# A change to a kernel

A Trainium2 kernel in raw Bass. Each change is traced through the code before it is run; then its result is given, and at the end why.

## The inputs

From the reference program:

~~~python
D_MODEL = 1024
BATCH = 1
SEQ = 1024
DEPTH = 1
DEC_BATCH = 8
DEC_SEQ = 1
PAST_LEN = 2048
PAGE_SIZE = 128
HEAD_DIM = 64
N_HEADS_SB = 8
SB_WIDTH = N_HEADS_SB * HEAD_DIM
SB_BLOCK = 128
SB_BIAS_INIT = -6.0
DIL_CONFIGS = ((128, 1), (512, 4), (2048, 16))
N_DIL_GROUPS = len(DIL_CONFIGS)
HEADS_PER_GROUP = 4
DIL_GROUP_WIDTH = HEADS_PER_GROUP * HEAD_DIM
DIL_WIDTH = N_DIL_GROUPS * DIL_GROUP_WIDTH
IN_SPLITS = (SB_WIDTH,) * 3 + (DIL_WIDTH,) * 3 + (D_MODEL,) * 2
IN_WIDTH = sum(IN_SPLITS)
ROPE_THETA = 10000.0
RMS_EPS = 1e-6
N_EXPERTS = 64
N_EXPERT_GROUPS = 8
TOPK_GROUPS = 4
TOP_K = 8
D_EXPERT = 256
D_SHARED = 256
ROUTED_SCALE = 2.5
MOE_BLOCK_PROMPT = 128
MOE_BLOCK_SAMPLE = 8
kernel_name = 'hybrid_stickbreak_dilated_moe_step'
F32 = jnp.float32
_drawn_inputs = setup_inputs
def setup_inputs(seed: int = 0) -> dict:
    key = jax.random.key(seed)
    ks = iter(jax.random.split(key, 32))
    def nrm(shape, scale=1.0):
        return jax.random.normal(next(ks), shape, jnp.float32) * scale
    def gain(shape):
        return 1.0 + nrm(shape, 0.02)
    n_pages = PAST_LEN // PAGE_SIZE
    n_used = DEC_BATCH * n_pages
    n_pool = n_used + max(1, n_used // 4)
    inp = {}
    inp['x_prompt'] = nrm((BATCH, SEQ, D_MODEL))
    inp['x_sample'] = nrm((DEC_BATCH, DEC_SEQ, D_MODEL))
    inp['cache_sb_kv'] = nrm((DEPTH, n_pool, PAGE_SIZE, 2, N_HEADS_SB, HEAD_DIM))
    inp['page_table'] = jax.random.permutation(next(ks), n_pool)[:n_used].reshape(DEC_BATCH, n_pages).astype(jnp.int32)
    for g, (win, _) in enumerate(DIL_CONFIGS):
        inp['cache_win%d_kv' % g] = nrm((DEPTH, DEC_BATCH, min(win, PAST_LEN), 2, HEADS_PER_GROUP, HEAD_DIM))
    inp['norm1_g'] = gain((DEPTH, D_MODEL))
    inp['w_in'] = nrm((DEPTH, D_MODEL, IN_WIDTH), D_MODEL ** -0.5)
    inp['qn_g'] = gain((DEPTH, HEAD_DIM))
    inp['kn_g'] = gain((DEPTH, HEAD_DIM))
    inp['sb_bias'] = SB_BIAS_INIT + nrm((DEPTH, N_HEADS_SB), 0.1)
    inp['w_br_a'] = nrm((DEPTH, SB_WIDTH, D_MODEL), SB_WIDTH ** -0.5)
    inp['w_br_b'] = nrm((DEPTH, DIL_GROUP_WIDTH, D_MODEL), DIL_GROUP_WIDTH ** -0.5)
    inp['w_out'] = nrm((DEPTH, D_MODEL, D_MODEL), D_MODEL ** -0.5)
    inp['norm2_g'] = gain((DEPTH, D_MODEL))
    inp['w_router'] = nrm((DEPTH, D_MODEL, N_EXPERTS), D_MODEL ** -0.5)
    inp['router_bias'] = nrm((DEPTH, N_EXPERTS), 0.01)
    inp['w_e_gate'] = nrm((DEPTH, N_EXPERTS, D_MODEL, D_EXPERT), D_MODEL ** -0.5)
    inp['w_e_up'] = nrm((DEPTH, N_EXPERTS, D_MODEL, D_EXPERT), D_MODEL ** -0.5)
    inp['w_e_down'] = nrm((DEPTH, N_EXPERTS, D_EXPERT, D_MODEL), D_EXPERT ** -0.5)
    inp['w_s_gate'] = nrm((DEPTH, D_MODEL, D_SHARED), D_MODEL ** -0.5)
    inp['w_s_up'] = nrm((DEPTH, D_MODEL, D_SHARED), D_MODEL ** -0.5)
    inp['w_s_down'] = nrm((DEPTH, D_SHARED, D_MODEL), D_SHARED ** -0.5)
    return inp
def setup_inputs(seed=0):
    import zlib
    import numpy as np
    out = dict(_drawn_inputs(seed))
    spreads = {}
    factors = {'qn_g': 3.554, 'kn_g': 3.178}
    for name, (base, spread) in spreads.items():
        noise = np.random.default_rng([zlib.crc32(name.encode()), seed]).standard_normal(out[name].shape)
        drawn = base * np.exp(spread * noise) if base else spread * noise
        out[name] = __import__('jax').numpy.asarray(drawn.astype(out[name].dtype))
    for name, factor in factors.items():
        out[name] = (out[name] * factor).astype(out[name].dtype)
    return out
~~~

## The kernel

This version passes the check below. Parts that the changes do not touch are left out, as marked.

~~~python
import math
from contextlib import ExitStack
import numpy as np
import concourse.bass as bass
from concourse import mybir
ALU = mybir.AluOpType
ACT = mybir.ActivationFunctionType
F32 = mybir.dt.float32
F32R = mybir.dt.float32r
I32 = mybir.dt.int32
AX_X = mybir.AxisListType.X
P = 128
D = 1024
S = 1024
NS = 8
T = S + NS
NT = S // P + 1
PAST = 2048
PAGE = 128
NPAGES = PAST // PAGE
HD = 64
SBH = 8
SBW = SBH * HD
# ... lines 24 to 26 left out
GH = 4
# ... lines 28 to 38 left out
NBLK = -(-((T * TOPK + E * (BLK - 1)) // BLK) // TURN) * TURN
SLOTS = NBLK * BLK
WHOLE = 4
SURE = T * TOPK // BLK // WHOLE * WHOLE
# ... lines 43 to 55 left out
def build(nc, a, o):
# ... lines 57 to 61 left out
    scratch = dict(
        ht=dram("ht_scratch", [P, KC * T]),
        samp=dram("samp_scratch", [NS, 3 * SBW + 3 * DW]),
        dv=dram("dv_scratch", [S, DW]),
        znew=dram("znew_scratch", [NS, NG * GH]),
        mde=dram("mde_scratch", [NS * NG * GH, 3]),
        od=dram("od_scratch", [NG, T, GW + 2 * GH]),
        x1=dram("x1_scratch", [T, D]),
        x2=dram("x2_scratch", [T, D]),
        h2=dram("h2_scratch", [T + 1, D]),
# ... lines 72 to 75 left out
    with ExitStack() as ctx:
# ... lines 77 to 89 left out
        with ExitStack() as attention:
            turned = attention.enter_context(nc.sbuf_tensor("turned", [P, 20, S], F32))
            phase_project(nc, a, o, scratch, ident, turned)
            oT = attention.enter_context(nc.sbuf_tensor("oT", [P, SBH // 2, T], F32))
            odT = attention.enter_context(nc.sbuf_tensor("odT", [P, GW // P, T], F32))
            phase_sample_window(nc, a, o, scratch, ident)
            phase_prompt_window(nc, a, o, scratch, ident, turned, odT)
            phase_stick(nc, a, o, scratch, turned, oT)
            nc.clear_and_free_semaphores(held)
            nc.all_engine_barrier()
            phase_gate(nc, a, o, scratch, turned, oT, odT)
# ... lines 101 to 105 left out
def phase_project(nc, a, o, sc, ident, turned):
# ... lines 107 to 113 left out
    with ExitStack() as ctx:
# ... lines 115 to 124 left out
        hT = sb("hT", [P, KC, T])
# ... lines 126 to 161 left out
        def stores(i):
# ... lines 163 to 170 left out
            if n >= 3:
                for half in range(items[i]["w"] // GW):
# ... lines 173 to 180 left out
                    w0 = r0 - (S - min(WIN[g], S))
# ... lines 182 to 186 left out
        with nc.Block() as block:
# ... lines 188 to 292 left out
            def _(dve):
# ... lines 294 to 308 left out
                    dve.scalar_tensor_tensor(h[:m, t % 2, :], xin[:m, t % 2, :], r, gain[:m, :], ALU.mult, ALU.mult).then_inc(h_ready, 1)
                for i in range(NI):
                    if not items[i]["normed"]:
                        continue
                    n, t = items[i]["n"], items[i]["t"]
                    m = rows_of(t)
                    x = stage[:m, i % NSTAGE, :]
                    xh = x.rearrange("p (h d) -> p h d", d=HD)
                    dve.wait_ge(sqr_ready, n_normed[i + 1])
                    dve.tensor_reduce(hss[:m, :], sqr[:m, :].rearrange("p (h d) -> p h d", d=HD), AX_X, ALU.add).then_inc(sqr_used, 1)
                    dve.wait_ge(hrms_ready, n_normed[i + 1])
                    chain(dve.reciprocal(hrs[:m, :], hrms[:m, :]))
                    chain(dve.tensor_tensor(xh, xh, hrs[:m, :].unsqueeze(2).broadcast_to([m, 8, HD]), ALU.mult))
                    chain(dve.tensor_tensor(x, x, qkgain[:m, n - 3, :], ALU.mult))
                    x4 = x.rearrange("p (h a d) -> p h a d", a=2, d=32)
                    A = ropeA[:m, :].rearrange("p (h a d) -> p h a d", a=2, d=32)
                    B = ropeB[:m, :].rearrange("p (h a d) -> p h a d", a=2, d=32)
                    c3 = cos[:m, t, :].unsqueeze(1).broadcast_to([m, 16, 32])
                    s3 = sin[:m, t, :].unsqueeze(1).broadcast_to([m, 8, 32])
                    dve.tensor_tensor(ropeA[:m, :].rearrange("p (h d) -> p h d", d=32), x.rearrange("p (h d) -> p h d", d=32), c3, ALU.mult)
                    dve.tensor_tensor(B[:, :, 0, :], x4[:, :, 1, :], s3, ALU.mult)
                    chain(dve.tensor_tensor(B[:, :, 1, :], x4[:, :, 0, :], s3, ALU.mult))
                    dve.tensor_tensor(x4[:, :, 0, :], A[:, :, 0, :], B[:, :, 0, :], ALU.subtract)
                    dve.tensor_tensor(x4[:, :, 1, :], A[:, :, 1, :], B[:, :, 1, :], ALU.add).then_inc(normed, 1)
            @block.tensor
            def _(pe):
                pe.wait_ge(consts_in, 28 * 16)
                for t in range(NT):
                    m = rows_of(t)
                    pe.wait_ge(h_ready, t + 1)
                    if t >= 2:
                        pe.wait_ge(hT_copied, t - 1)
                    hv = h[:m, t % 2, :].rearrange("p (q c) -> p c q", c=KC)
                    for c in range(KC):
                        last = pe.transpose(pT[:, 2 * (t % 2) + c // 4, (c % 4) * P:(c % 4) * P + m], hv[:, c, :], ident[:m, :m])
                    last.then_inc(hT_psum, 1)
                pe.wait_ge(hT_copied, NT)
                for i in range(NI + 2):
                    if i < NI:
                        n, t, w = items[i]["n"], items[i]["t"], items[i]["w"]
                        m = rows_of(t)
                        if t == 0:
                            pe.wait_ge(w_loaded[n % 2], 16 * (n // 2 + 1))
                        if i >= 4:
                            pe.wait_ge(stage_ready, i - 3)
                        for c in range(KC):
                            last = pe.matmul(pP[:m, i % 4, :w], hT[:, c, t * P:t * P + m], wbuf[:, n % 2, c, :w],
                                             start=(c == 0), stop=(c == KC - 1))
                        last.then_inc(p_ready, 1)
                    j = i - 2
                    if j >= 0 and items[j]["turned"]:
                        if items[j]["normed"]:
                            pe.wait_ge(normed, n_normed[j + 1])
                        else:
                            pe.wait_ge(stage_ready, j + 1)
                        if n_turned[j] >= 4:
                            pe.wait_ge(turn_copied, n_turned[j] - 3)
                        for c in range(4):
                            last = pe.transpose(pT[:, n_turned[j] % 4, c * P:(c + 1) * P],
                                                stage[:, j % NSTAGE, c * P:(c + 1) * P], ident[:, :])
                        last.then_inc(turn_psum, 1)
def phase_stick(nc, a, o, sc, turned, oT):
    QC = 512
    R = 2
    RZ = 3
    items = []
    for hp in range(SBH // 2):
        for c in range(S // QC):
            top = (c + 1) * QC // P - 1
            for kb in range(top, -1, -1):
                off = max(0, kb * P - c * QC)
                items.append(dict(hp=hp, c=c, kb=kb, off=off, first=kb == top, last=kb == 0, diag=kb * P >= c * QC,
                                  prev=min(QC, off + P) if kb * P >= c * QC else 0))
    NI = len(items)
    n_diag = [sum(x["diag"] for x in items[:i]) for i in range(NI + 1)]
    GP = 4
    NPC = NPAGES // GP
    NKB, NVB = 4, 5
    V_LAG = 7
    L = 5
# ... lines 389 to 395 stand in the diff
        return s if rest == 0 and 0 <= s < NS else None
    pool_kv = a["cache_sb_kv"][0].rearrange("n p a h d -> n p a (h d)")
    n_pool = pool_kv.shape[0]
    with ExitStack() as ctx:
        sb = lambda name, shape, dt=F32: ctx.enter_context(nc.sbuf_tensor(name, shape, dt))
        sem = sc["semaphore"]
        v = sb("v_rows", [P, S // P, SBW])
        bias = sb("bias", [P, SBH])
        ntri = sb("ntri", [P, P])
        nones = sb("nones", [P, P])
        before = sb("before", [P, P])
        low = sb("low", [P, R, 2, QC])
        soft = sb("soft", [P, R, 2, QC])
        later = sb("later", [P, 2, 2, QC])
        prob = sb("prob", [P, R, 2, QC])
        spare = turned[:, 8:, :].rearrange("p a b -> p (a b)")
        K1, Q1 = NKB * GP * SBW, (NKB * GP + 2) * SBW
        kbuf = spare[:, :K1].rearrange("p (n j d) -> p n j d", n=NKB, j=GP)
        q = spare[:, K1:Q1].rearrange("p (n d) -> p n d", n=2)
        prod = spare[:, Q1:Q1 + GP * SBW].rearrange("p (j d) -> p j d", j=GP)
        vbuf = sb("vbuf", [P, NVB, GP, SBW])
        pages = sb("pages", [1, NS * NPAGES], I32)
        s_z = sb("s_z", [P, 2, NPAGES, SBH])
        s_low = sb("s_low", [P, NPAGES, SBH])
        s_soft = sb("s_soft", [P, 2, NPAGES, SBH])
        s_logit = sb("s_logit", [P, NPAGES, SBH])
        s_prob = sb("s_prob", [P, 2, NPAGES, SBH])
        pZ = ctx.enter_context(nc.psum_tensor("pZ", [P, RZ, 2, QC], F32))
# ... lines 424 to 430 stand in the diff
        low_ready = sem("p_low_ready")
        exp_ready = sem("p_exp_ready")
        ln_ready = sem("p_ln_ready")
        soft_ready = sem("p_soft_ready")
        soft_masked = sem("p_soft_masked")
        later_ready = sem("p_later_ready")
        sums_ready = sem("p_sums_ready")
        prob_ready = sem("p_prob_ready")
        prob_masked = sem("p_prob_masked")
        pv_done = sem("p_pv_done")
        out_copied = sem("p_out_copied")
        pages_in = sem("s_pages_in")
        q_in = [sem(f"s_q_in{i}") for i in range(2)]
        k_in = [sem(f"s_k_in{i}") for i in range(NKB)]
        vs_in = [sem(f"s_v_in{i}") for i in range(NVB)]
        s_prod_ready = sem("s_prod_ready")
        s_score_ready = sem("s_score_ready")
        s_z_ready = sem("s_z_ready")
        s_low_ready = sem("s_low_ready")
        s_exp_ready = sem("s_exp_ready")
        s_ln_ready = sem("s_ln_ready")
        s_soft_ready = sem("s_soft_ready")
        s_sums_ready = sem("s_sums_ready")
        s_logit_ready = sem("s_logit_ready")
        s_prob_ready = sem("s_prob_ready")
        s_v_used = sem("s_v_used")
        s_out_copied = sem("s_out_copied")
        with nc.Block() as block:
            @block.sync
            def _(sp):
                sp.dma_start(pages[:, :], a["page_table"].rearrange("s (n a) -> a (s n)", a=1)).then_inc(pages_in, 16)
                sp.dma_start(bias[:, :], a["sb_bias"].broadcast_to([P, SBH])).then_inc(consts_in, 16)
                sp.dma_start(ntri[:, :], a["ntri"]).then_inc(consts_in, 16)
                sp.dma_start(nones[:, :], a["nones"]).then_inc(consts_in, 16)
                sp.dma_start(before[:, :], a["before"]).then_inc(consts_in, 16)
                sp.dma_start(v[:, :, :], o[2][0, 0, :, 1].rearrange("(t p) h d -> p t (h d)", p=P)).then_inc(v_in, 16)
                sp.wait_ge(pages_in, 16)
                for n in range(NS * NPC + V_LAG):
                    if n < NS * NPC:
                        s, c = divmod(n, NPC)
                        if c == 0:
                            if s >= 2:
                                sp.wait_ge(s_prod_ready, NPC * (s - 1))
                            sp.dma_start(q[:, s % 2, :], sc["samp"][s:s + 1, 0:SBW].broadcast_to([P, SBW])).then_inc(q_in[s % 2], 16)
                        if n >= NKB:
                            sp.wait_ge(s_prod_ready, n - NKB + 1)
                        for j in range(GP):
                            pg = sp.value_load(pages[0:1, n * GP + j:n * GP + j + 1], min_val=0, max_val=n_pool - 1)
                            sp.dma_start(kbuf[:, n % NKB, j, :], pool_kv[bass.ds(pg, 1), :, 0, :].rearrange("n p d -> (n p) d")).then_inc(k_in[n % NKB], 16)
                    m = n - V_LAG
                    if m >= 0:
                        if m >= NVB:
                            sp.wait_ge(s_v_used, m - NVB + 1)
                        for j in range(GP):
                            pg = sp.value_load(pages[0:1, m * GP + j:m * GP + j + 1], min_val=0, max_val=n_pool - 1)
                            sp.dma_start(vbuf[:, m % NVB, j, :], pool_kv[bass.ds(pg, 1), :, 1, :].rearrange("n p d -> (n p) d")).then_inc(vs_in[m % NVB], 16)
            @block.vector
            def _(dve):
                dve.wait_ge(consts_in, 64)
                for i in range(-1, TICKS):
                    j = i - 1
                    if 0 <= j < NI:
                        off, h = items[j]["off"], 2 * items[j]["hp"]
                        dve.wait_ge(ln_ready, j + 1)
                        if j >= R:
                            dve.wait_ge(sums_ready, j - R + 1)
                            dve.wait_ge(later_ready, j - R + 1)
                        for par in range(2):
                            last = dve.scalar_tensor_tensor(soft[:, j % R, par, off:], pZ[:, j % RZ, par, off:], bias[:, h + par:h + par + 1],
                                                            low[:, j % R, par, off:], ALU.add, ALU.max)
                        last.then_inc(soft_ready, 1)
                    j = i - 3
                    if 0 <= j < NI and items[j]["last"]:
                        it = items[j]
                        dve.wait_ge(pv_done, j + 1)
                        dve.tensor_copy(oT[:, it["hp"], it["c"] * QC:(it["c"] + 1) * QC], pO[:, :]).then_inc(out_copied, 1)
                    for c in range(NPC):
                        s = at(i, PRODUCT[c])
                        if s is not None:
                            n = s * NPC + c
                            if c == 0:
                                dve.wait_ge(q_in[s % 2], 16 * (s // 2 + 1))
                            dve.wait_ge(k_in[n % NKB], 16 * GP * (n // NKB + 1))
                            if n:
                                dve.wait_ge(s_score_ready, n)
                            dve.tensor_tensor(prod[:, :, :], kbuf[:, n % NKB], q[:, s % 2, :].unsqueeze(1).broadcast_to([P, GP, SBW]),
                                              ALU.mult).then_inc(s_prod_ready, 1)
                        s = at(i, SCORE[c])
                        if s is not None:
                            n = s * NPC + c
                            dve.wait_ge(s_prod_ready, n + 1)
                            if s >= 2:
                                dve.wait_ge(s_logit_ready, s - 1)
                            dve.tensor_reduce(s_z[:, s % 2, c * GP:(c + 1) * GP, :].rearrange("p a h -> p (a h)"),
                                              prod[:, :, :].rearrange("p a (h d) -> p (a h) d", d=HD), AX_X, ALU.add).then_inc(s_score_ready, 1)
                    s = at(i, LOW)
                    if s is not None:
                        z = s_z[:, s % 2, :, :]
                        dve.wait_ge(s_score_ready, NPC * (s + 1))
                        dve.tensor_tensor(z, z, bias[:, :].unsqueeze(1).broadcast_to([P, NPAGES, SBH]), ALU.add).then_inc(s_z_ready, 1)
                        dve.wait_ge(s_z_ready, s + 1)
                        if s:
                            dve.wait_ge(s_soft_ready, s)
                        dve.tensor_scalar(s_low[:, :, :], z, 30.0, None, ALU.min).then_inc(s_low_ready, 1)
                    s = at(i, SOFT)
                    if s is not None:
                        dve.wait_ge(s_ln_ready, s + 1)
                        if s >= 2:
                            dve.wait_ge(s_sums_ready, s - 1)
                        dve.tensor_tensor(s_soft[:, s % 2, :, :], s_low[:, :, :], s_z[:, s % 2, :, :], ALU.max).then_inc(s_soft_ready, 1)
                    s = at(i, LOGIT)
                    if s is not None:
                        dve.wait_ge(s_sums_ready, s + 1)
                        if s:
                            dve.wait_ge(s_prob_ready, s)
                        dve.tensor_tensor(s_logit[:, :, :], s_sums.rearrange("p (a h) -> p a h", h=SBH), s_z[:, s % 2, :, :],
                                          ALU.add).then_inc(s_logit_ready, 1)
                    j = i + 1
                    if j < NI:
                        off, h = items[j]["off"], 2 * items[j]["hp"]
                        dve.wait_ge(z_ready, j + 1)
                        if j >= R:
                            dve.wait_ge(soft_ready, j - R + 1)
                        for par in range(2):
                            last = dve.tensor_scalar(low[:, j % R, par, off:], pZ[:, j % RZ, par, off:], bias[:, h + par:h + par + 1], 30.0,
# ... lines 556 to 564 stand in the diff
                for i in range(NI + 1):
                    if i < NI:
                        it = items[i]
                        off, prev = it["off"], it["prev"]
                        pool.wait_ge(soft_ready, i + 1)
                        if it["diag"]:
                            d = soft[:, i % R, :, off:off + P]
                            pool.tensor_tensor(d, d, before[:, :].unsqueeze(1).broadcast_to([P, 2, P]), ALU.mult).then_inc(soft_masked, 1)
                            pool.wait_ge(soft_masked, n_diag[i + 1])
                        kk = it["kb"] % 2
                        dst, old, s_ = later[:, kk], later[:, 1 - kk], soft[:, i % R]
                        if i:
                            pool.wait_ge(sums_ready, i)
                        last = None
                        if prev > off:
                            last = pool.tensor_copy(dst[:, :, off:prev], s_[:, :, off:prev])
                        if prev < QC:
                            pool.wait_ge(later_ready, i)
                            last = pool.tensor_tensor(dst[:, :, prev:], old[:, :, prev:], s_[:, :, prev:], ALU.add)
                        last.then_inc(later_ready, 1)
                    j = i - 1
                    if j >= 0 and items[j]["diag"]:
                        pool.wait_ge(prob_ready, j + 1)
                        d = prob[:, j % R, :, items[j]["off"]:items[j]["off"] + P]
                        pool.tensor_tensor(d, d, before[:, :].unsqueeze(1).broadcast_to([P, 2, P]), ALU.mult).then_inc(prob_masked, 1)
            @block.scalar
            def _(act):
                act.wait_ge(consts_in, 64)
                for i in range(-1, TICKS):
                    if 0 <= i < NI:
                        off = items[i]["off"]
                        act.wait_ge(low_ready, i + 1)
                        act.activation(low[:, i % R, :, off:], low[:, i % R, :, off:], ACT.Exp).then_inc(exp_ready, 1)
                    j = i - 2
                    if 0 <= j < NI:
                        off, h = items[j]["off"], 2 * items[j]["hp"]
                        act.wait_ge(sums_ready, j + 1)
                        if j >= R:
                            act.wait_ge(pv_done, j - R + 1)
                        for par in range(2):
                            last = act.activation(prob[:, j % R, par, off:], pZ[:, j % RZ, par, off:], ACT.Exp, bias=bias[:, h + par:h + par + 1])
                        last.then_inc(prob_ready, 1)
                    s = at(i, PROB)
                    if s is not None:
                        act.wait_ge(s_logit_ready, s + 1)
                        if s >= 2:
                            act.wait_ge(s_v_used, NPC * (s - 1))
                        act.activation(s_prob[:, s % 2, :, :], s_logit[:, :, :], ACT.Exp).then_inc(s_prob_ready, 1)
                    s = at(i, LN)
                    if s is not None:
                        act.wait_ge(s_low_ready, s + 1)
                        act.activation(s_low[:, :, :], s_low[:, :, :], ACT.Exp).then_inc(s_exp_ready, 1)
                    if 0 <= i < NI:
                        off = items[i]["off"]
                        act.wait_ge(exp_ready, i + 1)
                        act.activation(low[:, i % R, :, off:], low[:, i % R, :, off:], ACT.Ln, bias=1.0).then_inc(ln_ready, 1)
                    if s is not None:
                        act.wait_ge(s_exp_ready, s + 1)
                        act.activation(s_low[:, :, :], s_low[:, :, :], ACT.Ln, bias=1.0).then_inc(s_ln_ready, 1)
            @block.tensor
            def _(pe):
                pe.wait_ge(consts_in, 64)
                pe.wait_ge(v_in, 16)
                for i in range(-1, TICKS):
                    j = i - 3
                    if 0 <= j < NI:
                        it = items[j]
                        off = it["off"]
                        pe.wait_ge(prob_ready, j + 1)
                        if it["diag"]:
                            pe.wait_ge(prob_masked, n_diag[j + 1])
                        n = it["hp"] * (S // QC) + it["c"]
                        if it["first"] and n:
                            pe.wait_ge(out_copied, n)
                        for par in range(2):
                            last = pe.matmul(pO[64 * par:64 * par + 64, off:], v[:, it["kb"], (2 * it["hp"] + par) * HD:(2 * it["hp"] + par + 1) * HD],
                                             prob[:, j % R, par, off:], start=it["first"], stop=it["last"], skip_group_check=True)
                        last.then_inc(pv_done, 1)
                    j = i - 1
                    if 0 <= j < NI:
                        it = items[j]
                        off, prev = it["off"], it["prev"]
                        pe.wait_ge(soft_ready, j + 1)
                        if it["diag"]:
                            pe.wait_ge(soft_masked, n_diag[j + 1])
                        for par in range(2):
                            last = pe.matmul(pZ[:, j % RZ, par, off:], ntri[:, :], soft[:, j % R, par, off:], start=False, stop=True, skip_group_check=True)
                        if not it["first"] and prev < QC:
                            pe.wait_ge(later_ready, j)
                            for par in range(2):
                                last = pe.matmul(pZ[:, j % RZ, par, prev:], nones[:, :], later[:, 1 - it["kb"] % 2, par, prev:],
                                                 start=False, stop=True, skip_group_check=True)
                        last.then_inc(sums_ready, 1)
                    j = i + 1
                    if j < NI:
                        it = items[j]
                        if j >= RZ:
                            pe.wait_ge(prob_ready, j - RZ + 1)
                        for par in range(2):
                            b = 64 * par
                            last = pe.matmul(pZ[:, j % RZ, par, it["off"]:], turned[b:b + 64, 4 + it["hp"], it["kb"] * P:(it["kb"] + 1) * P],
                                             turned[b:b + 64, it["hp"], it["c"] * QC + it["off"]:(it["c"] + 1) * QC],
                                             start=True, stop=True, skip_group_check=True)
                        last.then_inc(z_ready, 1)
                    s = at(i, SUMS)
                    if s is not None:
                        pe.wait_ge(s_soft_ready, s + 1)
                        if s:
                            pe.wait_ge(s_logit_ready, s)
                        pe.matmul(s_sums, ntri[:, :], s_soft[:, s % 2, :, :].rearrange("p a h -> p (a h)"), start=True, stop=True,
                                  skip_group_check=True)
                        for p in range(1, NPAGES):
                            last = pe.matmul(s_sums[:, :p * SBH].rearrange("p (a h) -> p a h", h=SBH), nones[:, :],
                                             s_soft[:, s % 2, p:p + 1, :].broadcast_to([P, p, SBH]),
                                             start=False, stop=True, skip_group_check=True)
                        last.then_inc(s_sums_ready, 1)
                    for c in range(NPC):
                        s = at(i, VALUES[c])
                        if s is not None:
                            m = s * NPC + c
                            if c == 0:
                                pe.wait_ge(s_prob_ready, s + 1)
# ... lines 687 to 697 stand in the diff
    caches = (a["cache_win0_kv"], a["cache_win1_kv"], a["cache_win2_kv"])
    Q0, K0, V0 = 3 * SBW, 3 * SBW + DW, 3 * SBW + 2 * DW
    with ExitStack() as ctx:
        sb = lambda name, shape, dt=F32: ctx.enter_context(nc.sbuf_tensor(name, shape, dt))
        sem = sc["semaphore"]
        kv = sb("kv_win", [P, NS, NG, 2 * GW])
        q = sb("q_win", [P, NS, DW])
        new = sb("new_rows", [NS, 3 * DW])
        prod = sb("prod_win", [P, 2, GW])
        prodn = sb("prod_new", [NS, DW])
        z = sb("z_win", [P, NR])
        znew = sb("z_new", [NS, NG * GH])
        zt = sb("z_turned", [NR, P + 1])
        mde = sb("mde", [NR, 3])
        nmax = sb("nmax", [NR, 1])
        mden = sb("mden", [NS, NG * GH, 3])
        em = sb("em", [P, NS, NG * GH, NS])
        vnew = sb("v_new_part", [NS, NG, GW])
        packed = sb("packed_win", [NS, NG, GW + 2 * GH])
        pA = ctx.enter_context(nc.psum_tensor("pA_win", [P, 512], F32))
        pB = ctx.enter_context(nc.psum_tensor("pB_win", [P, 512], F32))
        pV = ctx.enter_context(nc.psum_tensor("pV_win", [P, 2, 512], F32))
        q_in = sem("w_q_in")
        new_in = sem("w_new_in")
        kv_in = [sem(f"w_kv_in{g}") for g in range(NG)]
        prod_ready = sem("w_prod_ready")
        z_ready = sem("w_z_ready")
        step = sem("w_step")
        znew_ready = sem("w_znew_ready")
        znew_out = sem("w_znew_out")
        znew_back = sem("w_znew_back")
        zt_psum = sem("w_zt_psum")
        nmax_ready = sem("w_nmax_ready")
        e_ready = sem("w_e_ready")
        mde_ready = sem("w_mde_ready")
        mde_out = sem("w_mde_out")
        mde_back = sem("w_mde_back")
        e_psum = sem("w_e_psum")
        em_zero = sem("w_em_zero")
        em_ready = sem("w_em_ready")
        pv_done = sem("w_pv_done")
        packed_ready = sem("w_packed_ready")
        packed_out = sem("w_packed_out")
        with nc.Block() as block:
            @block.sync
            def _(sp):
                sp.dma_start(new[:, :], sc["samp"][:, Q0:]).then_inc(new_in, 16)
                for s in range(NS):
                    sp.dma_start(q[:, s, :], sc["samp"][s:s + 1, Q0:Q0 + DW].broadcast_to([P, DW])).then_inc(q_in, 16)
                for g in range(NG):
                    for s in range(NS):
                        src = caches[g][0, s].rearrange("(p r) a h d -> p r (a h d)", r=DIL[g])[:, 0, :]
                        sp.dma_start(kv[:, s, g, :], src).then_inc(kv_in[g], 16)
                sp.wait_ge(znew_ready, 1)
                sp.dma_start(sc["znew"], znew[:, :]).then_inc(znew_out, 16)
                sp.wait_ge(znew_out, 16)
                sp.dma_start(zt[:, P:P + 1], sc["znew"].rearrange("s (n a) -> (s n) a", a=1)).then_inc(znew_back, 16)
                sp.wait_ge(mde_ready, 1)
                sp.dma_start(sc["mde"], mde[:, :]).then_inc(mde_out, 16)
                sp.wait_ge(mde_out, 16)
                sp.dma_start(mden[:, :, :], sc["mde"].rearrange("(s n) c -> s n c", s=NS)).then_inc(mde_back, 16)
                sp.wait_ge(packed_ready, 1)
                for g in range(NG):
                    sp.dma_start(sc["od"][g, S:T, :], packed[:, g, :]).then_inc(packed_out, 16)
                sp.wait_ge(packed_out, 16 * NG)
            @block.gpsimd
            def _(pool):
                pool.memset(em[:, :, :, :], 0.0).then_inc(em_zero, 1)
            @block.vector
            def _(dve):
                steps = [0]
                def chain(ins):
                    steps[0] += 1
                    ins.then_inc(step, 1)
                    dve.wait_ge(step, steps[0])
                dve.wait_ge(new_in, 16)
                chain(dve.tensor_tensor(prodn[:, :], new[:, :DW], new[:, DW:2 * DW], ALU.mult))
                dve.tensor_reduce(znew[:, :], prodn[:, :].rearrange("p (n d) -> p n d", d=HD), AX_X, ALU.add).then_inc(znew_ready, 1)
                dve.wait_ge(q_in, 16 * NS)
                k = 0
                for g in range(NG):
                    dve.wait_ge(kv_in[g], 16 * NS)
                    for s in range(NS):
# ... lines 781 to 783 left out
                        dve.tensor_reduce(z[:, c:c + GH], prod[:, k % 2, :].rearrange("p (h d) -> p h d", d=HD), AX_X, ALU.add).then_inc(z_ready, 1)
# ... lines 785 to 788 left out
                chain(dve.tensor_reduce(mde[:, 0:1], zt[:, :], AX_X, ALU.max))
# ... lines 790 to 802 left out
                for g in range(NG):
                    dve.tensor_tensor(packed[:, g, :GW], pV[:NS, g // 2, (g % 2) * GW:(g % 2 + 1) * GW], vnew[:, g, :], ALU.add)
# ... lines 805 to 827 left out
def phase_prompt_window(nc, a, o, sc, ident, turned, odT):
    STEP = [min(d, S // P) for d in DIL]
    items = []
    for g in range(NG):
        for r in range(STEP[g]):
            for b in range(S // STEP[g] // P):
# ... lines 834 to 842 left out
    with ExitStack() as ctx:
# ... lines 844 to 859 left out
        pS = ctx.enter_context(nc.psum_tensor("pS_d", [P, 2, 2, GH // 2, 2 * P], F32))
# ... lines 861 to 882 left out
        with nc.Block() as block:
            @block.sync
            def _(sp):
                sp.dma_start(band[:, :], a["band"]).then_inc(consts_in, 16)
                sp.dma_start(pairs[:, :], a["pairs"]).then_inc(consts_in, 16)
                for i in range(NI + 2):
# ... lines 889 to 897 left out
                    if j >= 0:
                        it = items[j]
                        sp.wait_ge(packed_ready, j + 1)
                        sp.dma_start(token_rows(sc["od"][it["g"], :S, :], it, it["b"]), packed[:, j % 3, :]).then_inc(packed_out[j % 3], 16)
# ... lines 902 to 909 left out
            def _(pe):
                for i in range(NI + 2):
                    if i < NI:
# ... lines 913 to 916 left out
                        for h in range(GH):
# ... lines 918 to 920 left out
                            last = pe.matmul(pS[:, i % 2, h % 2, h // 2, :nk * P], qt, kt, start=True, stop=True)
# ... lines 922 to 983 left out
            def _(dve):
# ... lines 985 to 990 left out
                for i in range(NI + 2):
                    if i < NI:
# ... lines 993 to 1002 left out
                        dve.tensor_tensor(e[:, i % 2, :, :nk * P].rearrange("p (a b) n -> p b a n", b=2), pS[:, i % 2, :, :, :nk * P],
                                          mask.unsqueeze(1).unsqueeze(1).broadcast_to([P, 2, GH // 2, nk * P]), ALU.add).then_inc(s_masked, 1)
# ... lines 1005 to 1007 left out
                        chain(dve.tensor_reduce(packed[:, i % 3, GW:GW + GH], ev, AX_X, ALU.max))
# ... lines 1009 to 1013 left out
                for t in range(NT):
# ... lines 1015 to 1022 left out
                    chain(dve.tensor_tensor(den[:m, :], wd[:m, 0, :], wd[:m, 1, :], ALU.add))
                    chain(dve.tensor_tensor(den[:m, :], den[:m, :], wd[:m, 2, :], ALU.add))
# ... lines 1025 to 1032 left out
                    chain(dve.tensor_tensor(part[:m, 0, :], part[:m, 0, :], part[:m, 1, :], ALU.add))
                    dve.tensor_tensor(mixed[:m, t % 2, :], part[:m, 0, :], part[:m, 2, :], ALU.add).then_inc(mixed_ready, 1)
def phase_gate(nc, a, o, sc, turned, oT, odT):
    NC = T // 3
    G0 = 3 * SBW + 3 * DW
    flat = turned[:, :, :].rearrange("p a b -> p (a b)")
    hT = flat[:, :KC * T].rearrange("p (c t) -> p c t", c=KC)
    mixT = flat[:, KC * T:2 * KC * T].rearrange("p (c t) -> p c t", c=KC)
    w_view = a["w_in"][0].rearrange("(p c) n -> p c n", c=KC)
    NI = KC * 3
    with ExitStack() as ctx:
# ... lines 1044 to 1062 left out
        with nc.Block() as block:
            @block.sync
            def _(sp):
                sp.dma_start(flat[:, :KC * T], sc["ht"]).then_inc(h_in, 16)
# ... lines 1067 to 1081 left out
            def _(pe):
                pe.wait_ge(h_in, 16)
                for i in range(NI):
# ... lines 1085 to 1097 left out
                    for k, (w, x, nk) in enumerate(((wa, oT, SBW // P), (wb, odT, GW // P))):
# ... lines 1099 to 1121 left out
            def _(pool):
                pool.memset(zero[:, :], 0.0).then_inc(zero_set, 1)
                for i in range(NI):
                    f, n = divmod(i, 3)
                    pool.wait_ge(half_ready, 2 * (i + 1))
                    pool.tensor_tensor(mixT[:, f, n * NC:(n + 1) * NC], half[:, i % 2, 0, :], half[:, i % 2, 1, :], ALU.add).then_inc(mix_ready, 1)
def phase_out(nc, a, o, sc, ident, turned, scores):
    flat = turned[:, :, :].rearrange("p a b -> p (a b)")
    h2T = flat[:, :KC * T].rearrange("p (c t) -> p c t", c=KC)
    mixT = flat[:, KC * T:2 * KC * T].rearrange("p (c t) -> p c t", c=KC)
    with ExitStack() as ctx:
# ... lines 1133 to 1164 left out
        with nc.Block() as block:
            @block.sync
            def _(sp):
# ... lines 1168 to 1171 left out
                sp.dma_start(sc["h2"][T:T + 1, :], zero[:, :]).then_inc(zero_out, 16)
# ... lines 1173 to 1243 left out
            def _(dve):
# ... lines 1245 to 1250 left out
                for t in range(NT):
# ... lines 1252 to 1256 left out
                    dve.tensor_tensor(x1[:m, t % 2, :], pY[:m, t % 2, :], x[:m, t % 2, :], ALU.add).then_inc(x1_ready, 1)
# ... lines 1258 to 1262 left out
def phase_shared(nc, a, o, sc, turned):
    NC = T // 3
    NF = DE // P
    h2T = turned[:, :, :].rearrange("p a b -> p (a b)")[:, :KC * T].rearrange("p (c t) -> p c t", c=KC)
    with ExitStack() as ctx:
# ... lines 1268 to 1272 left out
        hid = sb("hid_s", [P, NF, T])
# ... lines 1274 to 1285 left out
        with nc.Block() as block:
# ... lines 1287 to 1334 left out
            def _(dve):
# ... lines 1336 to 1339 left out
                for t in range(NT):
# ... lines 1341 to 1345 left out
                    dve.tensor_tensor(x2[:m, t % 2, :], pY[:m, t % 2, :], x1[:m, t % 2, :], ALU.add).then_inc(x2_ready, 1)
def phase_route(nc, a, o, sc, ident, scores, dest, weight, expert_row, slot_token, slot_token_tail):
    W = NT * E
    with ExitStack() as ctx:
# ... lines 1350 to 1352 left out
        before = sb("before_r", [P, P])
        ones = sb("ones_r", [P, P])
        earlier = sb("earlier", [P, EG, EG])
# ... lines 1356 to 1407 left out
        with nc.Block() as block:
# ... lines 1409 to 1425 left out
            def _(pool):
                pool.memset(fill[:, :], T).then_inc(fill_set, 1)
# ... lines 1428 to 1449 left out
            def _(dve):
# ... lines 1451 to 1457 left out
                chain(dve.tensor_tensor(sel[:, :, :], scores[:, :, :], bc(rbias[:, :].unsqueeze(1), [P, NT, E]), ALU.add))
# ... lines 1459 to 1461 left out
                chain(dve.tensor_tensor(grp[:, :, :].rearrange("p t g -> p (t g)"), tops[:, :, 0], tops[:, :, 1], ALU.add))
# ... lines 1463 to 1468 left out
                chain(dve.tensor_tensor(gt[:, :, :, :], gt[:, :, :, :], eq[:, :, :, :], ALU.add))
                chain(dve.tensor_reduce(rank[:, :, :].rearrange("p t g -> p (t g)"), gt[:, :, :, :].rearrange("p t g h -> p (t g) h"), AX_X, ALU.add))
                chain(dve.tensor_scalar(rank[:, :, :], rank[:, :, :], float(TOPG), None, ALU.is_lt))
                chain(dve.tensor_scalar(gpen[:, :, :], rank[:, :, :], BIG, -BIG, ALU.mult, ALU.add))
# ... lines 1473 to 1476 left out
                chain(dve.tensor_tensor(s4, s4, g4, ALU.add))
# ... lines 1478 to 1486 left out
                chain(dve.tensor_reduce(wsum[:, :], w[:, :, :], AX_X, ALU.add))
                chain(dve.scalar_tensor_tensor(wsum[:, :], wsum[:, :], 1.0, valid[:, :], ALU.add, ALU.subtract))
# ... lines 1489 to 1492 left out
                for t in range(NT):
                    ins = dve.tensor_tensor(cum[:, t + 1, :], cum[:, t, :], mask[:, t, :], ALU.add)
# ... lines 1495 to 1500 left out
                for j in range(-(-T // BLK)):
                    chain(dve.scalar_tensor_tensor(nblk[:, :], count[:, :], float(j * BLK), nblk[:, :], ALU.is_gt, ALU.add))
                chain(dve.tensor_tensor_scan(end[:, :], ones[:, :E], nblk[:, :], 0.0, ALU.mult, ALU.add))
                chain(dve.tensor_scalar(hit[:, :], end[:, :], number[:, 0:1], None, ALU.is_le))
                chain(dve.tensor_reduce(eb[:, 0:1], hit[:, :], AX_X, ALU.add))
                chain(dve.tensor_scalar(eb[:, 1:2], eb[:, 0:1], float(E - 1), None, ALU.min))
                chain(dve.tensor_scalar(turn_used[:, :], turn_first[:, :], end[:, E - 1:E], None, ALU.is_lt))
                chain(dve.tensor_reduce(turns[:, :], turn_used[:, :], AX_X, ALU.add))
                dve.tensor_copy(ebi[:, :], eb[:, 1:2]).then_inc(eb_ready, 1)
                dve.tensor_scalar(turnsi[:, :], turns[:, :], -2.0, None, ALU.add).then_inc(eb_ready, 1)
                chain(dve.tensor_tensor(begin[:, :], end[:, :], nblk[:, :], ALU.subtract))
                chain(dve.tensor_scalar(begin[:, :], begin[:, :], float(BLK), 1.0, ALU.mult, ALU.add))
                chain(dve.tensor_tensor(slot[:, :8, :], pP[:, 0, :].rearrange("p (t e) -> p t e", e=E), bc(begin[:, :].unsqueeze(1), [P, 8, E]), ALU.add))
                chain(dve.tensor_tensor(slot[:, 8, :], pP[:, 1, :E], begin[:, :], ALU.add))
# ... lines 1515 to 1518 left out
                dve.tensor_scalar(dest[:, :], d8[:, :, :].rearrange("p t k -> p (t k)"), -1.0, None, ALU.add).then_inc(dest_ready, 1)
# ... lines 1520 to 1530 left out
def phase_experts(nc, a, o, sc, ident, expert_row, slot_token, slot_token_tail):
# ... lines 1532 to 1538 left out
    with ExitStack() as ctx:
# ... lines 1540 to 1573 left out
        with nc.Block() as block:
            def load_last(eng):
                assert T * TOPK > 2 * U * BLK
# ... lines 1577 to 1746 left out
def phase_combine(nc, a, o, sc, dest, weight):
    R = 8
    with ExitStack() as ctx:
# ... lines 1750 to 1757 left out
        with nc.Block() as block:
# ... lines 1759 to 1785 left out
            def _(dve):
                for t in range(NT):
                    m = rows_of(t)
                    dve.wait_ge(acc_in[t % 2], 16 * (t // 2 + 1))
                    for k in range(TOPK):
                        n = t * TOPK + k
                        dve.wait_ge(part_in[n % R], 16 * (n // R + 1))
                        dve.scalar_tensor_tensor(acc[:m, t % 2, :], part[:m, n % R, :], weight[:m, n:n + 1], acc[:m, t % 2, :],
                                                 ALU.mult, ALU.add).then_inc(added, 1)
# ... lines 1795 to 1798 left out
_OUTS = ([(1, S, D), (NS, 1, D), (1, 1, S, 2, SBH, HD), (1, NS, 1, 2, SBH, HD)]
         + [s for w in WIN for s in ((1, 1, min(w, S), 2, GH, HD), (1, NS, w, 2, GH, HD))])
def shape_constants():
# ... lines 1802 to 1810 left out
    c["valid"] = (tok < T).astype(np.float32)
# ... lines 1812 to 1817 left out
    share = DIL[2] // (S // P)
# ... lines 1819 to 1822 left out
    pos[:S] = np.arange(S)
    pos[S:] = PAST
# ... lines 1825 to 1842 left out
~~~

## The check

Each version is built for the chip and then run in the instruction-level simulator with its race detector on. The run must end, and the outputs must be finite and agree with the reference within bounds. A version can fail by a data race, a semaphore race, a deadlock, NaN or inf, wrong values, a read of memory that it has not written, or a refusal by the build. The simulator fills memory that was never written with NaN and refuses most reads of bytes that still belong to an earlier tile.

## Change 1, to the kernel above

~~~diff
--- before.py
+++ after.py
@@ -389,7 +389,7 @@
     PRODUCT = [0, 1, 2, 3]
     SCORE = [1, 2, 3, 4]
     LOW, LN, SOFT, SUMS, LOGIT, PROB = L, L + 1, L + 2, L + 3, L + 4, L + 5
-    VALUES = [L + 6, L + 6, L + 7, L + 7]
+    VALUES = [L + 6, L + 7, L + 8, L + 9]
     TICKS = max(NI + 5, (NS - 1) * L + VALUES[-1] + 1)
     def at(i, step):
         s, rest = divmod(i - step, L)
@@ -424,7 +424,7 @@
         pO = ctx.enter_context(nc.psum_tensor("pO", [P, QC], F32))
         pS = ctx.enter_context(nc.psum_tensor("pS", [P, 512], F32))
         s_sums = pS[:, :NPAGES * SBH]
-        s_out = pS[:, NPAGES * SBH:NPAGES * SBH + NS * 8]
+        s_out = pS[:, NPAGES * SBH:NPAGES * SBH + NS * 8 * NPC].rearrange("p (n b c) -> p n b c", b=2, c=NPC)
         consts_in = sem("p_consts_in")
         v_in = sem("p_v_in")
         z_ready = sem("p_z_ready")
@@ -556,9 +556,9 @@
                                                      ALU.add, ALU.min)
                         last.then_inc(low_ready, 1)
                 dve.wait_ge(s_v_used, NS * NPC)
-                view = s_out.rearrange("p (s c b) -> p b c s", c=4, b=2)
+                view = s_out.rearrange("p (s n) b c -> p b n s c", n=SBH // 2)
                 for b in range(2):
-                    dve.tensor_copy(oT[64 * b:64 * b + 64, :, S:T], view[64 * b:64 * b + 64, b, :, :]).then_inc(s_out_copied, 1)
+                    dve.tensor_reduce(oT[64 * b:64 * b + 64, :, S:T], view[64 * b:64 * b + 64, b], AX_X, ALU.add).then_inc(s_out_copied, 1)
             @block.gpsimd
             def _(pool):
                 pool.wait_ge(consts_in, 64)
@@ -687,11 +687,10 @@
                             pe.wait_ge(vs_in[m % NVB], 16 * GP * (m // NVB + 1))
                             for hp in range(SBH // 2):
                                 for j in range(GP):
-                                    last = pe.matmul(s_out[:, (s * 4 + hp) * 2:(s * 4 + hp) * 2 + 2],
+                                    last = pe.matmul(s_out[:, s * 4 + hp, :, c],
                                                      vbuf[:, m % NVB, j, hp * P:(hp + 1) * P],
                                                      s_prob[:, s % 2, c * GP + j, 2 * hp:2 * hp + 2],
-                                                     start=(c == 0 and hp == 0 and j == 0),
-                                                     stop=(c == NPC - 1 and j == GP - 1), skip_group_check=True)
+                                                     start=(hp == 0 and j == 0), stop=(j == GP - 1), skip_group_check=True)
                             last.then_inc(s_v_used, 1)
 def phase_sample_window(nc, a, o, sc, ident):
     NR = NS * NG * GH
~~~

### Trace

1. Hunks in order.
   - `VALUES` goes from ticks `L+6, L+6, L+7, L+7` to `L+6 .. L+9`. This affects PE order in the bank `pS`, `s_v_used` and the `TICKS` bound.
   - `s_out` grows from 64 to `NS * 8 * NPC` = 256 columns of `pS` (128..383) and becomes a view `p n b c` with n=32, b=2, c=4.
   - The final vector copy into `oT[..., S:T]` becomes a `tensor_reduce` over c.
   - The value matmul writes `s_out[:, s * 4 + hp, :, c]`, and its `start` is now set once per chunk.

2. Space and shapes. `pS` is `[P, 512]` F32, exactly one 2 KiB bank. `s_sums` holds columns 0..127 and `s_out` holds 128..383, so both still fit. With `pZ` (3*2 banks) and `pO` (1), the total is 8 banks, unchanged. The output of one matmul is `[128, 2]` with a step of 4 elements. The first column is 128 + (s*4+hp)*8 + c; the last, for s=7, hp=3, c=3, b=1, is 128 + 248 + 4 + 3 = 383. Inside the bank, fp32, legal; the Trainium skill's PSUM page charges a non-contiguous pattern only with slowness.

3. Does `start` per chunk spoil sums? The PSUM page says that a first matmul clears the bits of the whole bank in the quadrants written, not the data.
   - Chunk (s=0, c=0): hp=0, j=0 has `start=True`, clears all bits and writes columns 128 and 132. j=1..3 add there.
   - hp=1, j=0 has `start=False`; its columns 136 and 140 have clear bits, so it overwrites, then j=1..3 add.
   - Chunk c=1 clears again, but writes its own columns 129, 133, and so on. No chunk returns to an older chunk's columns.
   - PE issues a chunk's 16 matmuls in one run, and the 16 `s_sums` matmuls in one run, so neither group is cut by the other's clear.
   
   The numbers are right, and `SUMS` falling between chunks does not break accumulation.

4. Ticks. `at(i, step)` fires at i = step + 5s.
   - NI: per hp there are 4 + 8 = 12 items, times 4 = 48. `TICKS` = max(53, 35 + 14 + 1 = 50) = 53, so the last chunk at tick 49 runs.
   - PE chunks of s: 5s+11, 5s+12, 5s+13, 5s+14; the next sample starts at 5s+16. So m increases by one each time, and `s_v_used` counts m+1 as before, reaching 32 for `dve.wait_ge(s_v_used, NS * NPC)`.

5. Can the later chunks deadlock the loader? K load n comes after V load n-8 in SP's order, and that V load waits `s_v_used >= n - 12`. Product n = 4s+c runs at tick 5s+c. For c=0 the last value needed is n-13 = (s-4, 3) at tick 5s-6; for c=1 it is (s-3, 0) at 5s-4; for c=2, (s-3, 1) at 5s-3; for c=3, (s-3, 2) at 5s-2. All are earlier ticks. In reverse, value m needs V load m, issued in SP iteration m+7, which needs product m+3 and value m-5. For m = 4s this is product (s, 3) at tick 5s+3, before tick 5s+11. No cycle.

6. Is `s_prob` overwritten early? PROB(s+2), at tick 5s+20, waits `s_v_used >= NPC * (s + 1)`, which includes chunk (s, 3). `vbuf` reuse also waits `s_v_used`. Both close.

7. The final reduce. `"p (s n) b c -> p b n s c"` with n=4 maps s*4+hp correctly. `view[64b:64b+64, b]` is `[64, 4, 8, 4]`, reduced to `[64, 4, 8]`, matching `oT[64b.., :, S:T]`. There is one PSUM input, fp32, and both sides start at the same partition. Every column of 128..383 was written. The wait on `s_v_used` 32 orders it after the last value matmul, while `pS` sees no later PE write. Correct.

8. Who else touches bank `pS` while value matmuls run? The vector engine's LOGIT reads `s_sums`:
   `dve.wait_ge(s_sums_ready, s + 1)` then `dve.tensor_tensor(s_logit[:, :, :], s_sums...`, at tick 5s+9.
   Before the change, chunks of s-1 ran at ticks 5s+6 and 5s+7, ahead of SUMS(s) at 5s+8 in PE order. A matmul completes in program order, so they were finished before `s_sums_ready`. Chunks of s wait `pe.wait_ge(s_prob_ready, s + 1)`, which needs PROB(s), which waits `s_logit_ready` s+1. So the read stood between ordered PE writes.

9. After the change, chunks of s-1 run at 5s+6, 5s+7, 5s+8, 5s+9. Take s=1.
   - PE tick 13: SUMS(1) runs and raises `s_sums_ready` to 2. Later in the same tick, chunk (0, 2) writes `s_out` columns such as 130 and 134, in the same bank, all four quadrants.
   - PE tick 14: after z of item 15, chunk (0, 3) writes columns such as 131 and 135.
   - DVE tick 14: LOGIT(1) waits only `s_sums_ready >= 2` and `s_prob_ready >= 1`, then reads columns 0..127 of that bank on 128 partitions.

   Is there an edge? For chunk (0, 2) or (0, 3) before LOGIT(1), DVE would need to wait on `s_v_used` or on a later PE increment. Before LOGIT(1) in tick 14 its other waits include `ln_ready`, `sums_ready` j-R+1 and `s_score_ready`. With j=13 that `sums_ready` is 12, for item 11, issued before tick 13's chunk. The low stage at tick 13 waits `z_ready` 15 (item 14, also ahead of chunk (0, 2) on PE). `ln_ready` 14 passes through `low_ready` and `z_ready` of item 13, earlier still. `pv_done` is waited on only for `last` items: item 11 is last, and its copy also falls in tick 14, needing `pv_done` 12; that PE op is at PE tick 14, after chunk (0, 2) but before chunk (0, 3).

10. So in tick 14 chunk (0, 2) happens to be ordered by `pv_done`, while chunk (0, 3) is not. In the other direction, chunk (0, 3) waits on `vs_in` only (c is not 0). PE's earlier waits in tick 14 are `soft_ready` 14 and `prob_ready` 12/13; DVE raises `soft_ready` 14 before LOGIT(1), not after it. Nothing holds chunk (0, 3) until the read ends. For s=2, ticks 18 and 19: the item at j=16 is not `last` (the first last items are 3, 11, 15, 23), so chunk (1, 2) is unordered against LOGIT(2) as well.

11. Is disjointness in columns enough? The PSUM page states that a TensorE write and a VectorE read of one bank and quadrant at once raise a collision, disjoint columns included, and that the hardware does not arbitrate. PE's value chunk writes partitions 0..127, so every quadrant is shared. PE tick 14 reaches chunk (0, 3) after sums and z, while DVE reaches LOGIT(1) after the copy and score reduction, so the two lie close in time.

12. Weighing. Numbers, indices, liveness and slot reuse hold. The fault found is the `s_sums` read by LOGIT(s) against value chunks c=2 and c=3 of sample s-1 in the single bank `pS`, with no semaphore edge either way, for s = 1..7. The forecast is a PSUM bank conflict. The remaining doubt is whether the detector counts disjoint columns and whether each pair overlaps.

Verdict before the run: it fails with a data race (chance of passing: 24 in 100).

### Result

The version failed with a data race.

~~~text
PsumBankConflict: PSUM bank conflict (core 0): DVE READ(pS) and the earlier PE WRITE(pS) both use PSUM bank 7, partitions 0-31, and nothing orders them: the earlier instruction is PE instruction #1490 and engine DVE is only synchronized with PE instructions through #1480.
Prior Instruction I-9691 :  PE Matmult out=[dt.float32@pS_set+131:[[512, 128], [4, 2]]] in=[dt.float32@s_prob_set+120:[[256, 128], [1, 2]], dt.float32@vbuf_set+7680:[[10240, 128], [1, 128]]] start_tensor_calc=False stop_tensor_calc=True tile_size=(128, 128) tile_position=(0, 0) 
Current Instruction I-8135 : DVE TensorTensor wait:S[s_prob_ready]>=1 out=[dt.float32@s_logit_set:[[128, 128], [1, 128]]] in=[dt.float32@pS_set:[[512, 128], [1, 128]], dt.float32@s_z_set+128:[[256, 128], [1, 128]]] op=AluOpType.add  update:S[s_logit_ready]++1
~~~

## Trying a fix

Steps 9 and 10 found it: `pS_set+131` with `s_prob_set+120` is chunk (0, 3), hp 0, j 3, PE #1490; `s_z_set+128` marks LOGIT(1), whose DVE is synchronized only through #1480. Chunk (s, 2) needs the same cure.

~~~diff
--- before.py
+++ after.py
@@ -390,5 +390,5 @@
     SCORE = [1, 2, 3, 4]
     LOW, LN, SOFT, SUMS, LOGIT, PROB = L, L + 1, L + 2, L + 3, L + 4, L + 5
-    VALUES = [L + 6, L + 7, L + 8, L + 9]
+    VALUES = [L + 6, L + 7, L + 9, L + 10]
     TICKS = max(NI + 5, (NS - 1) * L + VALUES[-1] + 1)
     def at(i, step):
@@ -685,4 +685,6 @@
                             if c == 0:
                                 pe.wait_ge(s_prob_ready, s + 1)
+                            if c == 2 and s + 1 < NS:
+                                pe.wait_ge(s_logit_ready, s + 2)
                             pe.wait_ge(vs_in[m % NVB], 16 * GP * (m // NVB + 1))
                             for hp in range(SBH // 2):
~~~

Chunks 0 and 1 precede SUMS(s+1); chunks 2 and 3 now follow LOGIT(s+1). Waiting at L+8 would deadlock at LOGIT(1), since `pv_done` 12 comes at PE tick 14; at L+9 that matmul precedes the wait. The last chunk lands at tick 50, inside 53, chunk order stays, and loader dependencies point to earlier ticks. Remaining risk: a hidden fault in the final reduce. Chance of passing: 88 in 100.

The patched version passed the check.

The run confirms the cure: for s = 0..6, LOGIT(s+1) now stands between chunks 1 and 2 of sample s, so both orders rest on semaphores. It was one simulator run, not a chip. The forecast's feared fault in the final reduce did not appear. The four chunks keep separate ticks but skip `L + 8`, and for s = 0..6 PE starts chunks 2 and 3 only after that read. No run tested the two hunks separately.

## Why change 1 failed

The PSUM page's rule decides: a TensorE write and a VectorE read of one bank and quadrant at the same time collide even on disjoint columns, so each such pair needs an order. In the starting kernel every chunk of sample s-1 came before `SUMS` of sample s, so `s_sums_ready` covered it; chunks of s stood behind LOGIT through `s_prob_ready`. A chip would be harmed wherever the two overlap in time (not run).

The trace in hindsight. The forecast was right. Steps 9 and 10 decided it.

Step 12 is false in part: it says "no semaphore edge either way, for s = 1..7" for `c=2` and `c=3`. For s=1, `c=2` is ordered by `pv_done` 12, as step 10 found; `c=3` stays unordered for all seven. The patched version moves chunk (0, 2) to tick 14, behind that `pv_done`, so there it needs the new wait as well.

Step 10's list of PE waits in tick 14 omits `later_ready` 13 and `soft_masked`; neither depends on LOGIT(1). Step 9 wrongly names `s_score_ready` among the vector engine's waits of tick 14: that tick has no product and no LOW, and its score reduction waits `s_prod_ready` 12 and `s_logit_ready` 1, which the vector engine raises itself, so no PE edge is added. The result settles that the check counts disjoint columns of one bank.

To carry over. When matmuls into one part of a PSUM bank are spread over later ticks, check each one against every other engine's read or write of that bank in the same quadrants of 32 partitions, even at other columns, and find the semaphore edge for the last chunk as well as the first.
